# A change to a kernel

A Trainium2 kernel in Tile. Each change is traced through the code before it is run; then its result is given, and at the end why.

## The inputs

From the reference program:

~~~python
D_MODEL = 1024
BATCH = 1
SEQ = 1024
DEPTH = 1
DEC_BATCH = 8
DEC_SEQ = 16
PAST_LEN = 1024
CHUNK = 64
Q_BLOCK = 128
M_EXPAND = 2
D_INNER = M_EXPAND * D_MODEL
M_HEADDIM = 64
M_HEADS = D_INNER // M_HEADDIM
M_GROUPS = 8
M_HPG = M_HEADS // M_GROUPS
D_STATE = 128
CONV_K = 4
CONV_DIM = D_INNER + 2 * M_GROUPS * D_STATE
SSD_CHUNK = CHUNK
A_HEADS = 16
A_HEADDIM = 64
D_ATTN = A_HEADS * A_HEADDIM
IN_SIZES = (D_INNER, CONV_DIM, M_HEADS, D_ATTN, D_ATTN, D_ATTN, A_HEADS, D_ATTN, D_MODEL, D_MODEL)
D_IN = D_INNER + CONV_DIM + M_HEADS + 4 * D_ATTN + A_HEADS + 2 * D_MODEL
DN_ALPHA = (2 * DEPTH) ** 0.25
DN_BETA = (8 * DEPTH) ** -0.25
LN_EPS = 1e-5
RMS_EPS = 1e-5
kernel_name = 'hybrid_ssd_fox_stream_step'
~~~

The reference program's inputs, by name, type and shape:

~~~text
x_prompt: float32 [1, 1024, 1024]
x_sample: float32 [8, 16, 1024]
cache_k: float32 [1, 8, 1024, 16, 64]
cache_v: float32 [1, 8, 1024, 16, 64]
cache_logf: float32 [1, 8, 1024, 16]
state_ssm: float32 [1, 8, 32, 64, 128]
state_conv: float32 [1, 8, 3, 4096]
w_in: float32 [1, 1024, 12336]
conv_w: float32 [1, 4, 4096]
conv_b: float32 [1, 4096]
dt_bias: float32 [1, 32]
a_log: float32 [1, 32]
d_skip: float32 [1, 32]
mnorm_w: float32 [1, 2048]
b_f: float32 [1, 16]
b_merge: float32 [1, 2048]
w_br_m: float32 [1, 2048, 1024]
w_br_a: float32 [1, 1024, 1024]
w_out: float32 [1, 1024, 1024]
ln_g: float32 [1, 1024]
ln_b: float32 [1, 1024]
~~~

## The kernel

This version passes the check below. Parts that the changes do not touch are left out, as marked.

~~~python
from contextlib import ExitStack
import numpy as np
import concourse.bacc as bacc
import concourse.bass as bass
import concourse.tile as tile
from concourse import mybir
from concourse._compat import with_exitstack
from concourse.bass_utils import run_bass_kernel_spmd
F32 = mybir.dt.float32
F32R = mybir.dt.float32r
BF16 = mybir.dt.bfloat16
AF = mybir.ActivationFunctionType
ALU = mybir.AluOpType
PSUM = bass.MemoryType.PSUM
DRAM = bass.MemoryType.DRAM
P = 128
D = 1024
KT = 8
SEQ = 1024
NB = 8
NS = 8
T = SEQ + P
CW = 384
# ... lines 24 to 35 left out
def in_tiles():
    order = []
    for g in range(8):
        at = {"z0": Z0 + 256 * g, "z1": Z0 + 256 * g + 128, "x0": XS0 + 256 * g, "x1": XS0 + 256 * g + 128,
              "b": B0 + 128 * g, "c": C0 + 128 * g}
        order += [(at[n], 0.5 if n[0] == "z" else None) for n in GROUP_ORDER]
    gates = [(MM0 + 128 * j, 0.5) for j in range(8)] + [(MA0 + 128 * j, 0.5) for j in range(8)]
    order += gates[:GATES_SSD]
    for hp in range(8):
# ... lines 45 to 48 left out
CONST_COLS = {}
def constants():
    i = np.arange(P)
    st, t = i // 16, i % 16
    same = st[:, None] == st[None, :]
    parts = {
        "tri": i[:, None] <= i[None, :],
        "bd": same & (i[:, None] <= i[None, :]),
        "smask": st[:, None] == np.arange(8)[None, :],
# ... lines 58 to 61 left out
        "bdgt": same & (i[:, None] > i[None, :]),
    }
    out = []
    for group in (parts, late):
        at = 0
        for n, a in group.items():
            CONST_COLS[n] = (at, a.shape[1])
            at += a.shape[1]
        out.append(np.ascontiguousarray(np.concatenate(list(group.values()), 1).astype(np.float32)))
    return out
def masks():
# ... lines 73 to 81 stand in the diff
        self.gen, self.wait, self.later = None, 0.0, []
    def start(self, gen):
        self.drain()
        self.gen, self.wait = gen, 1.0
    def step(self):
        try:
            self.wait += next(self.gen)
        except StopIteration:
            self.gen = None
    def tick(self):
        for item in self.later[:]:
# ... lines 93 to 99 left out
    def after(self, ticks, fn):
        self.later.append([ticks, fn])
    def drain(self):
        while self.gen is not None:
            self.step()
        while self.later:
            self.later.pop(0)[1]()
@with_exitstack
def trunk_step(ctx: ExitStack, tc: tile.TileContext, I, O):
    nc = tc.nc
    ve, ac, po, te, sy = nc.vector, nc.scalar, nc.gpsimd, nc.tensor, nc.sync
    dr = ctx.enter_context(tc.tile_pool(name="dr", bufs=1, space=DRAM))
    ps = ctx.enter_context(tc.tile_pool(name="ps", bufs=1, space=PSUM))
    cp = ctx.enter_context(tc.tile_pool(name="cp", bufs=1))
    wp = ctx.enter_context(tc.tile_pool(name="wp", bufs=2))
    flow = Flow()
    def pt(tag, name):
        return ps.tile([P, 512], F32, tag=tag, name=name, bufs=2)
    banks = ["d"]
    def bank(name):
        banks.append(banks.pop(0))
        return pt(banks[-1], name)
    def ch(c):
        return slice(c * CW, (c + 1) * CW)
    ym_d = dr.tile([16, P, T], F32, name="ym_d")
# ... lines 125 to 140 stand in the diff
    epst = cp.tile([P, 1], F32, name="epst")
    todo = [(I["wdtf"], None, KT * 48)]
    todo += [(I["wt"][i], scale, 1024) for i, (_, scale) in enumerate(in_tiles())]
    todo += [(I["wbr"][i], None, 1024) for i in range(24)]
    todo += [(I["w_out"][k], 0.5, 1024) for k in range(2)]
    raws, ready, count = [], [], [0]
    def fetch():
        if todo:
            src, scale, cols = todo.pop(0)
            i = count[0]
            count[0] += 1
            raw = wp.tile([P, 1024], F32, tag="wr", name=f"wr{i}")
            with tc.high_priority(6000 if i > 1 else 0):
                sy.dma_start(raw[:, :cols], src)
            raws.append((i, raw, scale, cols))
    def split(more=True):
        if not raws:
            return
        i, raw, scale, cols = raws.pop(0)
        hi = wp.tile([P, 1024], F32R, tag="wh", name=f"wh{i}")
        lo = wp.tile([P, 1024], F32R, tag="wl", name=f"wl{i}")
        with tc.high_priority(6000):
            if scale is None:
                ac.copy(hi[:, :cols], raw[:, :cols])
                po.tensor_tensor(lo[:, :cols], raw[:, :cols], hi[:, :cols].bitcast(F32), ALU.subtract)
            else:
                ac.mul(hi[:, :cols], raw[:, :cols], scale)
                ve.scalar_tensor_tensor(lo[:, :cols], raw[:, :cols], scale, hi[:, :cols].bitcast(F32),
                                        ALU.mult, ALU.subtract)
        ready.append((hi, lo))
        if more:
            fetch()
    def next_w():
        w = ready.pop(0)
        split()
        return w
    def passes(out, n, wcol, rhs):
        for k in range(n):
            wh, wl = wcol(k)
            xh, xl = rhs(k)
            te.matmul(out, wh, xh, start=(k == 0), stop=False)
            te.matmul(out, wh, xl, start=False, stop=False)
            te.matmul(out, wl, xh, start=False, stop=(k == n - 1))
# ... lines 184 to 186 left out
    def x_slots(name):
        return [(xp.tile([P, KT, CW], F32R, tag=f"xhi{c}", name=f"{name}h{c}"),
                 xp.tile([P, KT, CW], F32R, tag=f"xlo{c}", name=f"{name}l{c}")) for c in range(NCH)]
    def dense(rhs, evac, m=P):
        hi, lo = next_w()
        for c in range(NCH):
            d = bank(f"d{count[0]}_{c}")[:m, :CW]
# ... lines 194 to 196 left out
    X = x_slots("x")
    ssd_stack = ExitStack()
    s1 = ssd_stack.enter_context(tc.tile_pool(name="s1", bufs=1))
# ... lines 200 to 205 left out
    ones = s1.tile([P, 32], F32, name="ones")
# ... lines 207 to 209 left out
    cst = s1.tile([P, ncol], F32, name="cst")
    ceo = s1.tile([P, 2, 4, 2, 16], F32, name="ceo")
    def C(n):
        at, w = CONST_COLS[n]
        return cst[:, at:at + w]
    spa = ssd_stack.enter_context(tc.tile_pool(name="spa", bufs=1))
    lazy = {}
    pro_stack = ExitStack()
    pp = pro_stack.enter_context(tc.tile_pool(name="pp", bufs=1))
    dbf = pp.tile([48, 1], F32, name="dbf")
# ... lines 220 to 232 stand in the diff
    def CP(n):
        at, w = CONST_COLS[n]
        return cpro[:, at:at + w]
    fetch()
    split(more=False)
    ve.memset(sgn[0:32, :], 1.0)
    ve.memset(sgn[32:48, :], -1.0)
    for c in range(NCH):
        for h in range(4):
            k = slice(2 * h, 2 * h + 2)
            xr = pp.tile([P, 2, CW], F32, tag="xr", name=f"xr{c}_{h}", bufs=4)
            sy.dma_start(xr[:], I["xT"][c][:, k, :])
            ac.copy(X[c][0][:, k, :], xr[:])
            ve.tensor_tensor(X[c][1][:, k, :], xr[:], X[c][0][:, k, :].bitcast(F32), ALU.subtract)
        if c == 0:
            sy.dma_start(dbf[:], I["dtfb"])
    fetch()
    sy.dma_start(ident[:], I["ident"])
    sy.dma_start(cst[:], I["const"])
    sy.dma_start(cpro[:], I["const2"])
    sy.dma_start(alog[:], I["a_log"].to_broadcast([P, 32]))
    sy.dma_start(dsk[:], I["d_skip"].to_broadcast([P, 32]))
    sy.dma_start(mcol[:], I["mnorm"])
# ... lines 256 to 262 stand in the diff
    dense(X, evac_dtf, m=48)
    def tables():
        po.memset(ones[:], 1.0)
        po.memset(fones[:], 1.0)
# ... lines 267 to 274 stand in the diff
        ve.tensor_scalar(cw[:], cw[:], 0.5, None, ALU.mult)
        ve.tensor_scalar(cb[:], cb[:], 0.5, None, ALU.mult)
        ac.activation(alog[:], alog[:], AF.Exp)
        yield 1
        tp = pt("t", "dtft")
        for b in range(9):
            te.transpose(tp[:, b * 48:(b + 1) * 48], dtf[:, b * P:(b + 1) * P], ident[0:48, 0:48])
        W9 = 9 * 48
        u, e, s, s2, pl = (pp.tile([P, W9], F32, name=n) for n in ("u", "e", "s", "s2", "pl"))
        ve.tensor_copy(u[:], tp[:, :W9])
        ac.activation(e[:], u[:], AF.Abs)
        ac.activation(e[:], e[:], AF.Exp, scale=-1.0)
        ve.tensor_scalar(s[:], e[:], 2.0, None, ALU.add)
        ve.reciprocal(s[:], s[:])
        ve.tensor_tensor(s[:], s[:], e[:], ALU.mult)
        ve.tensor_tensor(s2[:], s[:], s[:], ALU.mult)
        ve.tensor_scalar(pl[:], s2[:], 1.0 / 17, 1.0 / 15, ALU.mult, ALU.add)
        for n in (13, 11, 9, 7, 5, 3, 1):
            ve.tensor_tensor(pl[:], pl[:], s2[:], ALU.mult)
            ve.tensor_scalar(pl[:], pl[:], 1.0 / n, None, ALU.add)
        ve.tensor_tensor(pl[:], pl[:], s[:], ALU.mult)
        ve.tensor_scalar(u[:], u[:], 0.0, None, ALU.max)
        ve.scalar_tensor_tensor(u[:], pl[:], 2.0, u[:], ALU.mult, ALU.add)
        uv = u[:].rearrange("p (b c) -> p b c", c=48)
        ve.tensor_copy(dtm[:], uv[:, :, 0:32])
        ve.scalar_tensor_tensor(catm[:, :, 0:32], dtm[:], -1.0,
                                alog[:, None, :].to_broadcast([P, 9, 32]), ALU.mult, ALU.mult)
        ve.tensor_scalar(catm[:, :, 32:48], uv[:, :, 32:48], -1.0, None, ALU.mult)
        sy.dma_start(O["logf"], catm[:, :, 32:48])
        yield 8
        ve.memset(sfx[:, SEQ:SEQ + 1], 0.0)
        for q in range(1, -1, -1):
            d = pt("u", f"sfx{q}")
            for j in range(4):
                te.matmul(d[:, j * P:(j + 1) * P], clf[:, 4 * q + j, :], CP("trige"), start=True, stop=True)
            for j in range(3, -1, -1):
                b = 4 * q + j
                ve.tensor_scalar(sfx[:, b * P:(b + 1) * P], d[:, j * P:(j + 1) * P],
                                 sfx[:, (b + 1) * P:(b + 1) * P + 1], None, ALU.add)
            yield 4
        po.tensor_scalar(nsf[:], sfx[:, 1:SEQ + 1], -1.0, None, ALU.mult)
        sy.dma_start(cs_d[:, 0:SEQ], nsf[:])
        yield 20
        cf = catm[:].rearrange("p b c -> p (b c)")
        q1 = pt("y", "q1")
        te.matmul(q1[:, :384], C("tri"), cf[:, :384], start=True, stop=True)
# ... lines 321 to 326 stand in the diff
        te.matmul(q2[:, :384], CP("trigt"), cf[:, :384], start=True, stop=True)
        te.matmul(q2[:, 384:432], CP("bdgt"), cf[:, 384:432], start=True, stop=True)
        q2v = q2[:, :432].rearrange("p (b c) -> p b c", c=48)
        ac.activation(wdt[:], q2v[:, :, 0:32], AF.Exp)
        ma = pp.tile([P, 8, 32], F32, name="ma")
        ve.tensor_tensor(ma[:], catm[:, 8:9, 0:32].to_broadcast([P, 8, 32]),
                         C("smask")[:, :, None].to_broadcast([P, 8, 32]), ALU.mult)
        yield 2
# ... lines 335 to 340 stand in the diff
        te.matmul(q4[:, :256], fones[:], ma[:].rearrange("p b h -> p (b h)"), start=True, stop=True)
        ac.activation(eas[:], q4[:, :256].rearrange("p (b h) -> p b h", h=32), AF.Exp)
        yield 2
        for c in range(NCH):
            d = pt("t", f"fm{c}")
            for j in range(3):
                b = 3 * c + j
                te.matmul(d[:48, j * P:(j + 1) * P], catm[:, b, :], C("tri") if b < 8 else C("bd"),
# ... lines 349 to 366 stand in the diff
            raw = spa.tile([P, PAD + 256 + 8 * SW], F32, tag="raw", name=f"raw{name}_{c}", bufs=5)
            acc = spa.tile([P, CW], F32, tag="acc", name=f"acc{name}_{c}", bufs=16)
            n = CW if c < 2 else 256
            w3, bias = cw[:, ct, 3:4], cb[:, ct:ct + 1]
            if c == 0:
                po.memset(raw[:, 0:PAD], 0.0)
            else:
                po.tensor_copy(raw[:, 0:PAD], raws_[-1][:, CW:CW + PAD])
            ac.copy(raw[:, PAD:PAD + n], d[:, :n])
            ac.activation(acc[:], d, AF.Identity, bias=bias, scale=w3)
            parts = [(acc[:, :n], lambda j: raw[:, j:j + n])]
            if c == 2:
                sv = raw[:, PAD + 256:].rearrange("p (b w) -> p b w", w=SW)
                po.tensor_copy(sv[:, :, 0:3], sconv.rearrange("p (b w) -> p b w", w=3))
                ac.copy(sv[:, :, 3:], d[:, 256:].rearrange("p (b w) -> p b w", w=16))
                parts.append((acc[:, 256:].rearrange("p (b w) -> p b w", w=16), lambda j: sv[:, :, j:j + 16]))
                po.tensor_copy(nconv[:, 0:3], raw[:, 256:259])
                po.tensor_copy(nconv[:, 3:].rearrange("p (b w) -> p b w", w=3), sv[:, :, 16:])
            for a, src in parts:
                for j in range(3):
                    ve.scalar_tensor_tensor(a, src(j), cw[:, ct, j:j + 1], a, ALU.mult, ALU.add)
            ac.activation(raw[:, :CW], acc[:], AF.Tanh)
            ve.scalar_tensor_tensor(acc[:], raw[:, :CW], 1.0, acc[:], ALU.add, ALU.mult)
            raws_.append(raw)
            out.append(acc)
        dense(X, evac)
        return out
    def silu_dense(pool, tag, name, bufs, whole=None):
        out = []
        def evac(c, d):
            if whole is None:
                z = pool.tile([P, CW], F32, tag=tag, name=f"{name}_{c}", bufs=bufs)[:]
# ... lines 399 to 401 left out
            ve.scalar_tensor_tensor(z, z, 1.0, d, ALU.add, ALU.mult)
            out.append(z)
        dense(X, evac)
        return out
    def group_dense(g):
# ... lines 407 to 409 left out
        ct = dict(x0=(2 * g, 0), x1=(2 * g + 1, 1), b=(16 + g, 2), c=(24 + g, 3))
        r = {}
        for n in GROUP_ORDER:
            if n[0] == "z":
                r[n] = silu_dense(spa, "z", f"z{g}{n}", 9)
            else:
                i, at = ct[n]
                r[n] = conv_dense(i, f"{g}{n}", sconv[:, at, :], nconv[:, at, :])
        sy.dma_start(O["conv"][g], nconv[:])
        return r
    def group(g, r):
# ... lines 421 to 424 left out
        hs = slice(4 * g, 4 * g + 4)
        Y = 2.25
        st = {"S": None}
        xdt, wx, bt, Sb, mm, ces, yps, cbms = {}, {}, {}, {}, {}, {}, {}, {}
        sqs = sp.tile([P, 3, CW], F32, tag="sqs", name=f"sqs{g}", bufs=1)
        def transp(b):
            c, js = b // 3, slice(b % 3 * P, (b % 3 + 1) * P)
            tp = pt("t", f"tp{g}_{b}")
            for i in range(2):
                te.transpose(tp[:, i * P:(i + 1) * P], xs[i][c][:, js], ident[:])
            te.transpose(tp[:, 256:384], Bf[c][:, js], ident[:])
# ... lines 436 to 444 left out
            parts = sp.tile([P, 768], F32R, tag="parts", name=f"parts{g}", bufs=1)
# ... lines 446 to 452 left out
        def stack():
            stk = sp.tile([112, 4, 384], F32R, tag="stk", name=f"stk{g}", bufs=1)
            src = up_d[g].rearrange("(q i t) c -> i t q c", q=4, i=2)
# ... lines 456 to 461 left out
        def cbt(c):
            cbp = pt("t", f"cb{g}_{c}")
            for j in range(3):
                js = slice(j * P, (j + 1) * P)
# ... lines 466 to 473 left out
        def states(c):
            blks = range(3 * c, min(3 * c + 3, 8))
            dS = []
            for j, b in enumerate(blks):
                if j % 2 == 0:
                    d = pt("u", f"dS{g}_{b}")
                at = slice(256 * (j % 2), 256 * (j % 2) + 256)
# ... lines 481 to 484 left out
                Sn = sp.tile([P, 4, 64], F32, tag="S", name=f"S{g}_{b}", bufs=4)
# ... lines 486 to 491 left out
        def rows(c, i):
# ... lines 493 to 512 left out
        def readout(c, i):
            yp = pt("y", f"y{g}_{c}_{i}")
            for j in range(3):
                b, js = 3 * c + j, slice(j * P, (j + 1) * P)
# ... lines 517 to 552 left out
        def sample_decay(q):
            sv = s0[:].rearrange("p b (h d) -> p b h d", h=4)
            for bb in range(2 * q, 2 * q + 2):
                po.tensor_tensor(sv[:, bb], sv[:, bb],
                                 eas[:, bb, hs][:, :, None].to_broadcast([P, 4, 64]), ALU.mult)
        def sample_state(h, stk):
            sv = s0[:].rearrange("p (h q i) c -> p h i q c", h=2, i=2)
            for i in range(2):
                up = pt("u", f"up{g}_{h}_{i}")
                rows_ = slice(64 * i, 64 * i + 48)
                for q in range(2):
                    te.matmul(up[:, 256 * q:256 * q + 256], stk[rows_, 2 * h + q, 0:128],
                              stk[rows_, 2 * h + q, 128:384], start=True, stop=True)
                part = sv[:, h, i]
                ve.tensor_tensor(part, part, up[:].rearrange("p (q c) -> p q c", q=2), ALU.add)
        rows(0, 0)
        rows(0, 1)
        for c in range(NCH):
            for j in range(3):
                transp(3 * c + j)
                yield Y
                if c and j == 0:
                    for i in range(2):
                        readout(c - 1, i)
                        rows(c, i)
                        yield Y
            cbt(c)
            yield Y
            if c == 2:
                stk = stack()
                sample_out()
                yield Y
            decay(c, 0)
            yield Y
# ... lines 587 to 590 left out
            yield Y
            decay(c, 1)
            yield Y
        readout(2, 0)
        yield Y
        readout(2, 1)
        yield Y
        for h in range(2):
            sample_state(h, stk)
            yield Y
        sy.dma_start(O["ssm_s"][g], s0[:])
        sy.dma_start(O["ssm_p"][g], st["S"][:])
        pss = pt("u", f"ss{g}")
        for c in range(NCH):
            te.matmul(pss[32 * c:32 * c + 32, :CW], ones[:], sqs[:, c, :], start=True, stop=True)
        srow = sp.tile([P, CW], F32, tag="yt", name=f"srow{g}", bufs=2)
        ac.copy(srow[:96, :], pss[:96, :CW])
        for c in range(NCH):
            sy.dma_start(ss_d[g:g + 1, ch(c)], srow[32 * c:32 * c + 1, :])
    def gate_dense(j, pool, tag, bufs):
        def evac(c, d):
            t = pool.tile([P, CW], F32, tag=tag, name=f"gate{j}_{c}", bufs=bufs)
            ac.activation(t[:], d, AF.Tanh, bias=bcol[:, j:j + 1])
            sy.dma_start(gate_d[j][:, ch(c)], t[:])
        dense(X, evac)
    def halves(c):
        n = CW if c < 2 else 256
        return slice(0, n), slice(c * CW, c * CW + n)
    def pair_dense(hp):
        fp = lazy["fp"]
# ... lines 621 to 627 stand in the diff
                tp = pt("y", f"vt{hp}_{c}")
                for j in range(3):
                    te.transpose(tp[:, j * P:(j + 1) * P], vf[:, j * P:(j + 1) * P], ident[:])
                ac.copy(vt[:, 3 * c:3 * c + 3, :], tp[:, :CW].rearrange("p (b d) -> p b d", b=3))
            flow.after(2, turn)
        dense(X, evac_v)
        gs = r["gs"] = fp.tile([P, T], F32, tag="gs", name=f"gs{hp}", bufs=2)
        silu_dense(fp, None, None, None, whole=gs)
        qst = r["qst"] = [fp.tile([P, SEQ], F32R, tag=f"qst{e}", name=f"qst{hp}_{e}", bufs=1) for e in range(2)]
        qbd = r["qbd"] = fp.tile([P, 8, 2, 16], F32, tag="qbd", name=f"qbd{hp}", bufs=2)
        po.memset(qbd[:], 0.0)
        def evac_q(c, d):
            a, b = halves(c)
            for e in range(2):
                hr = slice(64 * e, 64 * e + 64)
                lr = slice(64 - 64 * e, 128 - 64 * e)
                ac.copy(qst[e][hr, b], d[hr, a])
                ve.tensor_tensor(qst[e][lr, b], d[hr, a], qst[e][hr, b].bitcast(F32), ALU.subtract)
                if c == 2:
                    ve.tensor_copy(qbd[hr, :, e, :], d[hr, 256:].rearrange("p (b w) -> p b w", w=16))
        dense(X, evac_q)
        kh = r["kh"] = [fp.tile([P, SEQ], F32R, tag=f"kh{e}", name=f"kh{hp}_{e}", bufs=1) for e in range(2)]
        kl = r["kl"] = [fp.tile([P, SEQ], F32R, tag=f"kl{e}", name=f"kl{hp}_{e}", bufs=1) for e in range(2)]
# ... lines 651 to 657 stand in the diff
                po.tensor_copy(knew[:], kf[:, 256:])
            for e in range(2):
                hr = slice(64 * e, 64 * e + 64)
                lr = slice(64 - 64 * e, 128 - 64 * e)
                ac.copy(kh[e][hr, b], d[hr, a])
                ve.tensor_tensor(kl[e][hr, b], d[hr, a], kh[e][hr, b].bitcast(F32), ALU.subtract)
                sy.dma_start(kh[e][lr, b].bitcast(F32), kh[e][hr, b].bitcast(F32))
                sy.dma_start(kl[e][lr, b].bitcast(F32), kl[e][hr, b].bitcast(F32))
        dense(X, evac_k)
# ... lines 667 to 722 stand in the diff
                for j in range(m):
                    te.transpose(tp[:, j * P:(j + 1) * P], prob[:, (b0 + j) * P:(b0 + j + 1) * P], ident[:])
                src = tp[:, :m * P].rearrange("p (b d) -> p b d", b=m)
                if (i + turn) % 2:
                    ac.copy(PT[:, b0:b0 + m, :], src)
# ... lines 728 to 766 stand in the diff
            if i == 2:
                te.matmul(sps[:, :P], ident_bf[:], mask_bf[:, half, :], start=True, stop=False)
            kc = kvs.pop(0) if i < 2 else None
            for j in range(4):
                ql = qbd[:, 4 * half + j].rearrange("p e q -> p (e q)")
# ... lines 772 to 782 stand in the diff
                s["o"] = pt("u", f"so{hp}_{half}")
            vc = kvs.pop(0)
            for kb in range(4 * part, (4, 9)[part]):
                for j in range(4):
                    rhs = vc[:, j, (kb % 4) * P:(kb % 4) * P + P] if kb < 8 else vt[:, 8, :]
# ... lines 788 to 794 stand in the diff
            te.transpose(tp[:, :P], st[half]["os"][:], ident[:])
            tv = tp[:, :P].rearrange("p (b e q) -> p b e q", b=4, e=2)
            gv = gs[:, SEQ + 64 * half:SEQ + 64 * half + 64].rearrange("p (b q) -> p b q", b=4)
# ... lines 798 to 848 stand in the diff
    pro_stack.close()
    lazy["spb"] = ssd_stack.enter_context(tc.tile_pool(name="spb", bufs=1))
    for g in range(1, 8):
        flow.start(group(g - 1, r))
        r = group_dense(g)
    flow.start(group(7, r))
    for j in range(GATES_SSD):
        gate_dense(j, spa, "z", 9)
    flow.drain()
# ... lines 858 to 870 stand in the diff
    mg = ExitStack()
    accp = mg.enter_context(tc.tile_pool(name="accp", bufs=1))
    acc = accp.tile([P, 8, T], F32, name="acc")
    m2 = ExitStack()
    mp = m2.enter_context(tc.tile_pool(name="mp", bufs=1))
    ssr = mp.tile([P, 72], F32, name="ssr")
    sy.dma_start(ssr[:], ss_d[:].rearrange("g t -> (g t)").rearrange("(p j) -> p j", p=P))
    ac.activation(ssr[:], ssr[:], AF.Sqrt, bias=epst[:], scale=1.0 / 256)
    ve.reciprocal(ssr[:], ssr[:])
    sy.dma_start(rs_d[:].rearrange("g t -> (g t)").rearrange("(p j) -> p j", p=P), ssr[:])
    rb = {}
    def load_rows(src_y, kts, slots, norm):
        for i, kt in enumerate(kts):
            y = mp.tile([P, T], F32, tag="yr", name=f"yr{norm}{kt}", bufs=2)
            sy.dma_start(y[:], src_y[kt])
            if norm:
                g = kt // 2
                if kt % 2 == 0 or not rb:
                    rb[0] = mp.tile([P, T], F32, tag="rsb", name=f"rsb{kt}", bufs=1)
                    sy.dma_start(rb[0][:], rs_d[g:g + 1, :].to_broadcast([P, T]))
                ve.scalar_tensor_tensor(y[:], y[:], mcol[:, kt:kt + 1], rb[0][:], ALU.mult, ALU.mult)
            for c in range(NCH):
                h, l = slots[c][0][:, i, :], slots[c][1][:, i, :]
                ac.copy(h, y[:, ch(c)])
                ve.tensor_tensor(l, y[:, ch(c)], h.bitcast(F32), ALU.subtract)
            yield 3
    def a_slots(name):
        return [(mp.tile([P, 4, CW], F32R, tag=f"ahi{c}", name=f"{name}h{c}"),
                 mp.tile([P, 4, CW], F32R, tag=f"alo{c}", name=f"{name}l{c}")) for c in range(NCH)]
    def quarter(slots, evac):
        for u in range(4):
            wh, wl = next_w()
            for jj in range(2):
                for c in range(NCH):
                    d = bank(f"dq{count[0]}_{jj}_{c}")[:, :CW]
                    at = jj * 512
                    passes(d, 4, lambda k: (wh[:, at + k * P:at + k * P + P], wl[:, at + k * P:at + k * P + P]),
# ... lines 908 to 914 left out
    for j in range(GATES_SSD + GATES_FOX, 16):
        gate_dense(j, mp, "gt", 4)
# ... lines 917 to 919 left out
    quarter(A0, lambda j, c, d: ac.copy(acc[:, j, ch(c)], d))
# ... lines 921 to 923 left out
    whole(B0s, lambda j, c, d: ve.tensor_tensor(acc[:, j, ch(c)], acc[:, j, ch(c)], d, ALU.add))
    flow.drain()
    gt = {}
    def gate_in(j, c):
        t = mp.tile([P, CW], F32, tag="gt", name=f"g{j}_{c}", bufs=4)
        sy.dma_start(t[:], gate_d[j][:, ch(c)])
        return t
    def evac_m(j, c, d):
        a = acc[:, j, ch(c)]
        t = gate_in(j, c)
        ve.tensor_tensor(a, a, d, ALU.add)
        ve.scalar_tensor_tensor(a, t[:], 1.0, a, ALU.add, ALU.mult)
# ... lines 936 to 954 left out
        raw = wp.tile([P, 1024], F32, tag="wr", name=f"wor{k}")
# ... lines 956 to 964 left out
    for c in range(NCH):
# ... lines 966 to 972 left out
        for j in range(3):
            b = 3 * c + j
            js = slice(j * P, (j + 1) * P)
            r = op.tile([P, D], F32, tag="r", name=f"r{b}", bufs=3)
            w = 512 if b < 8 else 256
            st = op.tile([P, 4, 6], F32, tag="st", name=f"st{b}", bufs=2)
# ... lines 979 to 997 left out
def host_inputs(a):
    f = {k: np.asarray(v) for k, v in a.items()}
    c = np.ascontiguousarray
    I = {}
# ... lines 1002 to 1005 left out
    def cols(m, at, n=P):
# ... lines 1007 to 1012 left out
    def half(m):
# ... lines 1014 to 1039 left out
def host_outputs(r):
# ... lines 1041 to 1045 left out
    kp, ks = heads(r["k"])
# ... lines 1047 to 1059 left out
    I = {n: nc.dram_tensor(f"in_{n}", a.shape, mybir.dt.from_np(a.dtype), kind="ExternalInput").ap()
         for n, a in arrays.items()}
# ... lines 1062 to 1066 left out
~~~

## The check

Each version is built for the chip and then run in the instruction-level simulator with its race detector on. The run must end, and the outputs must be finite and agree with the reference within bounds. A version can fail by a data race, a semaphore race, a deadlock, NaN or inf, wrong values, a read of memory that it has not written, or a refusal by the build. The simulator fills memory that was never written with NaN and refuses most reads of bytes that still belong to an earlier tile. Tile gives a tile its slot at its first write; tiles of one tag take their slots in the order in which the code first writes them, while other ready work may be reordered; a deadlock over slots is found when the kernel is built.

## Change 1, to the kernel above

~~~diff
--- before.py
+++ after.py
@@ -73,9 +73,10 @@
     i = np.arange(P)
     st, t = i // 16, i % 16
     b4, q = i // 32, i % 16
-    out = [i[None, :] > i[:, None]]
+    out = []
     for half in range(2):
         out.append(~((st[None, :] == (4 * half + b4)[:, None]) & (t[None, :] <= q[:, None])))
+    out += [np.ones((P, P), bool), i[:, None] > i[None, :], np.zeros((P, P), bool)]
     return np.ascontiguousarray(np.stack([np.where(m, BIG, 0.0) for m in out], 1).astype(np.float32))
 class Flow:
     def __init__(self):
@@ -125,16 +126,15 @@
     ya_d = dr.tile([8, P, T], F32, name="ya_d")
     ss_d = dr.tile([8, T], F32, name="ss_d")
     rs_d = dr.tile([8, T], F32, name="rs_d")
-    cp_d = dr.tile([16, SEQ], F32, name="cp_d")
+    mn_d = dr.tile([8, 4, 2, 256], F32, name="mn_d")
     cs_d = dr.tile([P, SEQ + P], F32, name="cs_d")
     up_d = dr.tile([8, P, 768], F32, name="up_d")
     ac_d = dr.tile([32, T], F32, name="ac_d")
-    rc_d = dr.tile([8, 16, P], F32, name="rc_d")
+    rc_d = dr.tile([8, 4, 2, 256], F32, name="rc_d")
     gate_d = dr.tile([16, P, T], F32, name="gate_d")
     ident = cp.tile([P, P], F32, name="ident")
     ident_bf = cp.tile([P, P], BF16, name="ident_bf")
-    mask_bf = cp.tile([P, 2, P], BF16, name="mask_bf")
-    pmask = cp.tile([P, P], F32, name="pmask")
+    ckt = cp.tile([P, 8, 16], F32, name="ckt")
     dcol = cp.tile([P, 16], F32, name="dcol")
     mcol = cp.tile([P, 16], F32, name="mcol")
     bcol = cp.tile([P, 16], F32, name="bcol")
@@ -220,13 +220,13 @@
     sgn = pp.tile([48, 1], F32, name="sgn")
     alog = pp.tile([P, 32], F32, name="alog")
     dsk = pp.tile([P, 32], F32, name="dsk")
-    mk = pp.tile([P, 3, P], F32, name="mk")
     clf = pp.tile([P, 8, P], F32, name="clf")
     sfx = pp.tile([P, SEQ + 1], F32, name="sfx")
     nsf = pp.tile([P, SEQ], F32, name="nsf")
     catm = pp.tile([P, 9, 48], F32, name="catm")
     dtf = pp.tile([48, T], F32, name="dtf")
-    ff = pp.tile([16, T], F32, name="ff")
+    ff = pp.tile([16, P], F32, name="ff")
+    pre = pp.tile([P, 8, 16], F32, name="pre")
     acf = pp.tile([32, T], F32, name="acf")
     cpro = pp.tile([P, I["const2"].shape[1]], F32, name="cpro")
     fones = pp.tile([P, P], F32, name="fones")
@@ -256,7 +256,6 @@
     sy.dma_start(bcol[:], I["b_merge"])
     sy.dma_start(cw[:], I["conv_w"])
     sy.dma_start(cb[:], I["conv_b"])
-    sy.dma_start(mk[:], I["masks"])
     sy.dma_start(clf[:], I["cache_logf"])
     def evac_dtf(c, d):
         ve.tensor_scalar(dtf[:, ch(c)], d, dbf[:, 0:1], sgn[:, 0:1], ALU.add, ALU.mult)
@@ -267,8 +266,6 @@
         po.memset(ceo[:], 0.0)
         po.memset(epst[:], EPS)
         ac.copy(ident_bf[:], ident[:])
-        ac.copy(mask_bf[:], mk[:, 1:3, :])
-        ac.copy(pmask[:], mk[:, 0, :])
         ve.tensor_copy(dcol[0:64, :], dsk[0:64, :].rearrange("p (c e) -> p c e", e=2)[:, :, 0])
         ve.tensor_copy(dcol[64:128, :], dsk[64:128, :].rearrange("p (c e) -> p c e", e=2)[:, :, 1])
         ve.tensor_scalar(bcol[:], bcol[:], 0.5, None, ALU.mult)
@@ -321,6 +318,7 @@
         te.matmul(q1[:, 384:432], C("bd"), cf[:, 384:432], start=True, stop=True)
         q1v = q1[:, :432].rearrange("p (b c) -> p b c", c=48)
         ve.tensor_scalar(nacum[:], q1v[:, :, 0:32], -1.0, None, ALU.mult)
+        ve.tensor_copy(ckt[:], q1v[:, 0:8, 32:48])
         ac.activation(xac[:], q1v[:, 8, 0:32], AF.Exp)
         yield 2
         q2 = pt("y", "q2")
@@ -335,6 +333,10 @@
         q3 = pt("y", "q3")
         te.matmul(q3[:, :384], fones[:], cf[:, :384], start=True, stop=True)
         q3v = q3[:, :384].rearrange("p (b c) -> p b c", c=48)
+        ve.memset(pre[:, 0, :], 0.0)
+        for b in range(1, 8):
+            ve.tensor_tensor(pre[:, b, :], pre[:, b - 1, :], q3v[:, b - 1, 32:48], ALU.add)
+        ve.tensor_tensor(ckt[:], ckt[:], pre[:], ALU.add)
         ac.activation(ea[:], q3v[:, :, 0:32], AF.Exp)
         yield 2
         q4 = pt("y", "q4")
@@ -349,18 +351,12 @@
                           start=True, stop=True)
             ac.copy(acf[:, ch(c)], d[0:32, :CW])
             sy.dma_start(ac_d[:, ch(c)], acf[:, ch(c)])
-            for j in range(3):
-                b = 3 * c + j
-                bs = slice(b * P, (b + 1) * P)
-                if 0 < b < 8:
-                    ve.tensor_scalar(ff[:, bs], d[32:48, j * P:(j + 1) * P], ff[:, b * P - 1:b * P], None, ALU.add)
-                else:
-                    ve.tensor_copy(ff[:, bs], d[32:48, j * P:(j + 1) * P])
+            if c == 2:
+                ve.tensor_copy(ff[:], d[32:48, 256:384])
             yield 3
-        sy.dma_start(cp_d[:], ff[:, :SEQ])
         csv = cs_d[:].rearrange("(hp b e) k -> hp b e k", b=8, e=2)
         for b in range(8):
-            sy.dma_start(csv[:, b, :, SEQ:], ff[:, SEQ:])
+            sy.dma_start(csv[:, b, :, SEQ:], ff[:])
     def conv_dense(ct, name, sconv, nconv):
         out, raws_ = [], []
         def evac(c, d):
@@ -621,7 +617,7 @@
         r = {}
         vt = r["vt"] = fp.tile([P, 9, P], F32, tag="vt", name=f"vt{hp}", bufs=2)
         def evac_v(c, d):
-            vf = fp.tile([P, CW], F32, tag="kv1", name=f"vf{hp}_{c}", bufs=4)
+            vf = fp.tile([P, CW], F32, tag="kv1", name=f"vf{hp}_{c}", bufs=3)
             ac.copy(vf[:], d)
             sy.dma_start(O["v"][hp][:, ch(c)], vf[:])
             def turn():
@@ -651,7 +647,7 @@
         knew = r["knew"] = fp.tile([P, P], F32, tag="knew", name=f"knew{hp}", bufs=2)
         def evac_k(c, d):
             a, b = halves(c)
-            kf = fp.tile([P, CW], F32, tag="kv1", name=f"kf{hp}_{c}", bufs=4)
+            kf = fp.tile([P, CW], F32, tag="kv1", name=f"kf{hp}_{c}", bufs=3)
             ac.copy(kf[:], d)
             sy.dma_start(O["k"][hp][:, ch(c)], kf[:])
             if c == 2:
@@ -667,56 +663,106 @@
         return r
     def pair(hp, r):
         fp = lazy["fp"]
+        X_ = mybir.AxisListType.X
         vt, gs, qst, qbd, kh, kl, knew = (r[n] for n in ("vt", "gs", "qst", "qbd", "kh", "kl", "knew"))
-        cbias = []
-        for e in range(2):
-            t = fp.tile([P, SEQ], F32, tag="cbias", name=f"cbias{hp}_{e}", bufs=2)
-            h = 2 * hp + e
-            sy.dma_start(t[:], cp_d[h:h + 1, :].to_broadcast([P, SEQ]))
-            cbias.append(t)
-        rsum = fp.tile([P, 8, 2], F32, tag="rsum", name=f"rsum{hp}", bufs=2)
+        rsum = fp.tile([P, 4, 16], F32, tag="rsum", name=f"rsum{hp}", bufs=1)
         def kv(src, name):
             t = fp.tile([P, 4, 512], F32, tag="kv", name=name, bufs=2)
             sy.dma_start(t[:], src)
             return t
         kvs = [kv(I["cache_k"][hp, 0, i], f"kc{hp}_0_{i}") for i in range(2)]
-        def reduce_to(prob, ks, sps, bias, mn, i):
-            ve.tensor_tensor_reduce(prob[:, ks], sps, bias, scale=1.0, scalar=3.0e38, op0=ALU.add, op1=ALU.min,
-                                    accum_out=mn[:, i:i + 1])
-        def softmax(prob, n, mn, k, sums):
-            at = 0
-            if k > 1:
-                ve.tensor_reduce(mn[:, 3:4], mn[:, 0:k], mybir.AxisListType.X, ALU.min)
-                at = 3
-            ac.activation(prob[:, :n], prob[:, :n], AF.Exp, bias=mn[:, at:at + 1], scale=-1.0, accum_out=sums)
-        def new_rows(name):
-            return (fp.tile([P, T], F32, tag="prob", name=f"p{name}", bufs=3),
-                    fp.tile([P, 4], F32, tag="mn", name=f"mn{name}", bufs=6))
-        def scores(qb, e):
-            prob, mn = new_rows(f"{hp}_{qb}_{e}")
-            n = (qb + 1) * P
-            ql = qst[e][:, qb * P:(qb + 1) * P]
-            last = fp.tile([P, P], F32, tag="last", name=f"last{hp}_{qb}_{e}", bufs=2)
-            po.tensor_tensor(last[:], cbias[e][:, n - P:n], pmask[:], ALU.add)
-            pieces = 0
-            for k0 in range(0, n, 512):
-                wr = min(512, n - k0)
-                w = max(256, wr)
-                sps = pt("t", f"s{hp}_{qb}_{e}_{k0}")
-                te.matmul(sps[:, :w], ql, kh[e][:, k0:k0 + w], start=True, stop=False)
-                te.matmul(sps[:, :w], ql, kl[e][:, k0:k0 + w], start=False, stop=True)
-                full = min(wr, n - P - k0)
-                if full:
-                    ks = slice(k0, k0 + full)
-                    reduce_to(prob, ks, sps[:, :full], cbias[e][:, ks], mn, pieces)
-                    pieces += 1
-                if k0 + wr == n:
-                    reduce_to(prob, slice(n - P, n), sps[:, wr - P:wr], last[:], mn, pieces)
-                    pieces += 1
-            softmax(prob, n, mn, pieces, rsum[:, qb, e:e + 1])
-            return prob
+        S, minr, mb = {}, {}, {}
+        def rows_of(j):
+            tag, n = ("st8", 8) if j == 3 else ("st6", 6)
+            if j == 0:
+                for e in range(2):
+                    S[0, e] = S[1, e][:, 4:6, :]
+                return
+            for e in range(2):
+                t = fp.tile([P, n, 256], F32, tag=tag, name=f"st{hp}_{j}_{e}", bufs=2)
+                S[j, e] = t[:, 0:2 * j + 2, :] if j > 1 else t
+        def scores(j, i):
+            if i == 0:
+                rows_of(j)
+            qs = slice(256 * j, 256 * j + 256)
+            for e in range(2):
+                h = 2 * hp + e
+                sps = pt("t", f"s{hp}_{j}_{e}_{i}")
+                for x in range(2):
+                    ks = slice((2 * i + x) * P, (2 * i + x + 1) * P)
+                    o = sps[:, 256 * x:256 * x + 256]
+                    te.matmul(o, kh[e][:, ks], qst[e][:, qs], start=True, stop=False)
+                    te.matmul(o, kl[e][:, ks], qst[e][:, qs], start=False, stop=True)
+                for x in range(2):
+                    kb = 2 * i + x
+                    o, col = sps[:, 256 * x:256 * x + 256], ckt[:, kb, h:h + 1]
+                    if i == j:
+                        at = 2 + 1 - x
+                        ve.scalar_tensor_tensor(S[j, e][:, kb, :], o, col,
+                                                mask_bf[:, at:at + 2, :].rearrange("p a q -> p (a q)"),
+                                                ALU.add, ALU.add)
+                    else:
+                        ac.activation(S[j, e][:, kb, :], o, AF.Identity, bias=col)
+            if i == 0:
+                S[j, "f"] = fp.tile([P, 2, 256], F32, tag="fold", name=f"fm{hp}_{j}", bufs=1)
+            for e in range(2):
+                f = S[j, "f"][:, e, :]
+                for kb in (2 * i, 2 * i + 1)[i == 0:]:
+                    ve.tensor_tensor(f, S[j, e][:, 0, :] if kb == 1 else f, S[j, e][:, kb, :], ALU.min)
+        def turn(f, out, op, name):
+            t = fp.tile([P, 256], F32, tag="turn", name=f"t{name}", bufs=1)
+            ve.transpose(t[:], f)
+            ve.tensor_reduce(out, t[:].rearrange("p (b k) -> p b k", k=32), X_, op)
+        def across(src, m, op, name):
+            tp = pt("y", f"ac{name}{hp}")
+            te.transpose(tp[:m, :P], src, ident[:])
+            row = fp.tile([64, 32], F32, tag="row", name=f"row{name}{hp}", bufs=2)
+            ve.tensor_reduce(row[:m, :], tp[:m, :P].rearrange("p (g q) -> p q g", g=4), X_, op)
+            return row
+        def mins(j, at, unit):
+            if unit not in minr:
+                minr[unit] = fp.tile([P, 2, 16], F32, tag="minr", name=f"minr{hp}_{unit}", bufs=2)
+            for e in range(2):
+                turn(S[j, "f"][:, e, :], minr[unit][:, at, 8 * e:8 * e + 8], ALU.min, f"m{hp}_{j}_{e}")
+        def share(unit, js):
+            n, j0 = len(js), js[0]
+            row = across(minr[unit][:, 0:n, :].rearrange("p j b -> p (j b)"), 16 * n, ALU.min, f"m{unit}_")
+            sy.dma_start(mn_d[hp, j0:j0 + n].rearrange("j e (b q) -> (j e b) q", q=32), row[:16 * n, :])
+            t = fp.tile([P, 2 if unit == "a" else 1, 2, 256], F32, tag="mb" if unit == "b" else "mb2",
+                        name=f"mb{hp}_{unit}", bufs=1)
+            sy.dma_start(t[:, 0:n], mn_d[hp, j0:j0 + n].rearrange("j e q -> (j e q)")[None].to_broadcast([P, 512 * n]))
+            for i, j in enumerate(js):
+                mb[j] = t[:, i]
+        def weights(j, part, parts):
+            n = 2 * j + 2
+            k0, k1 = n * part // parts, n * (part + 1) // parts
+            for e in range(2):
+                w = S[j, e][:, k0:k1, :]
+                eng = ve if j < 2 else po
+                eng.tensor_tensor(w, w, mb[j][:, e, None, :].to_broadcast([P, k1 - k0, 256]), ALU.subtract)
+                ac.activation(w, w, AF.Exp, scale=-1.0)
+        def values(j, part=0, parts=1):
+            n = 2 * j + 2
+            if part == 0:
+                S[j, "o"] = pt("u", f"o{hp}_{j}")
+            o = S[j, "o"]
+            for kb in range(n * part // parts, n * (part + 1) // parts):
+                q0 = P if kb == n - 1 else 0
+                for e in range(2):
+                    te.matmul(o[64 * e:64 * e + 64, q0:256], vt[:, kb, 64 * e:64 * e + 64], S[j, e][:, kb, q0:256],
+                              start=(kb == 0), stop=(kb == n - 1))
+            if part == parts - 1:
+                qs = slice(256 * j, 256 * j + 256)
+                ve.tensor_tensor(gs[:, qs], gs[:, qs], o[:, :256], ALU.mult)
+        def sums(j):
+            n = 2 * j + 2
+            for e in range(2):
+                f = fp.tile([P, 256], F32, tag="sfold", name=f"fs{hp}_{j}_{e}", bufs=1)
+                for kb in range(1, n):
+                    po.tensor_tensor(f[:], S[j, e][:, 0, :] if kb == 1 else f[:], S[j, e][:, kb, :], ALU.add)
+                turn(f[:], rsum[:, j, 8 * e:8 * e + 8], ALU.add, f"s{hp}_{j}_{e}")
         def turned(prob, nb, name, turn):
-            PT = fp.tile([P, 9, P], F32, tag="PT", name=f"PT{name}", bufs=3)
+            PT = fp.tile([P, 9, P], F32, tag="st6", name=f"PT{name}", bufs=2)
             for i, b0 in enumerate(range(0, nb, 4)):
                 m = min(4, nb - b0)
                 tp = pt("y", f"tp{name}_{b0}")
@@ -728,39 +774,27 @@
                 else:
                     ve.tensor_copy(PT[:, b0:b0 + m, :], src)
             return PT
-        def values(qb, PTs):
-            o = pt("u", f"o{hp}_{qb}")
-            for kb in range(qb + 1):
-                for e in range(2):
-                    te.matmul(o[64 * e:64 * e + 64, :P], vt[:, kb, 64 * e:64 * e + 64], PTs[e][:, kb, :],
-                              start=(kb == 0), stop=(kb == qb))
-            qs = slice(qb * P, (qb + 1) * P)
-            ve.tensor_tensor(gs[:, qs], gs[:, qs], o[:, :P], ALU.mult)
-        rows = [(qb, e) for qb in range(8) for e in range(2)]
-        probs, PTs = {}, {}
-        for i in range(len(rows) + 4):
-            if i < len(rows):
-                probs[i] = scores(*rows[i])
-                yield YF
-            if 0 <= i - 2 < len(rows):
-                qb, e = rows[i - 2]
-                PTs[i - 2] = turned(probs.pop(i - 2), qb + 1, f"{hp}_{qb}_{e}", e)
-                yield YF
-            if i >= 4 and i % 2 == 1 and i - 5 < len(rows):
-                values(rows[i - 5][0], (PTs.pop(i - 5), PTs.pop(i - 4)))
-                yield YF
-        ve.reciprocal(rsum[:], rsum[:])
-        yield YF
+        def reduce_to(prob, ks, sps, bias, mn, i):
+            ve.tensor_tensor_reduce(prob[:, ks], sps, bias, scale=1.0, scalar=3.0e38, op0=ALU.add, op1=ALU.min,
+                                    accum_out=mn[:, i:i + 1])
+        def softmax(prob, mn, sums):
+            ve.tensor_reduce(mn[:, 3:4], mn[:, 0:3], X_, ALU.min)
+            ac.activation(prob[:], prob[:], AF.Exp, bias=mn[:, 3:4], scale=-1.0, accum_out=sums)
         st = {}
-        def s_bias(half):
+        biases = {}
+        def s_bias(half, i):
+            if (half, i) in biases or half > 1:
+                return
             r0 = hp * 16 + half * 8
-            t = fp.tile([P, T], F32, tag="sbias", name=f"sb{hp}_{half}", bufs=1)
-            sy.dma_start(t[:], cs_d[r0:r0 + 8, None, :].to_broadcast([8, 16, T]))
-            return t
+            w = 512 if i < 2 else P
+            t = biases[half, i] = fp.tile([P, w], F32, tag="sbias", name=f"sb{hp}_{half}_{i}", bufs=2)
+            sy.dma_start(t[:], cs_d[r0:r0 + 8, None, 512 * i:512 * i + w].to_broadcast([8, 16, w]))
         def s_scores(half, i):
             if i == 0:
-                prob, mn = new_rows(f"s{hp}_{half}")
-                st[half] = dict(prob=prob, mn=mn, bias=s_bias(half))
+                prob = fp.tile([P, T], F32, tag="st8", name=f"ps{hp}_{half}", bufs=2)
+                mn = fp.tile([P, 4], F32, tag="mn", name=f"mns{hp}_{half}", bufs=4)
+                st[half] = dict(prob=prob, mn=mn)
+            s_bias(half, i)
             s = st[half]
             w = 512 if i < 2 else P
             sps = pt("t", f"ss{hp}_{half}_{i}")
@@ -772,11 +806,15 @@
                 te.matmul(sps[32 * j:32 * j + 32, :w], ql, kc[:, j, :] if i < 2 else knew[:],
                           start=(i < 2), stop=True)
             ks = slice(512 * i, 512 * i + w)
-            reduce_to(s["prob"], ks, sps[:, :w], s["bias"][:, ks], s["mn"], i)
+            reduce_to(s["prob"], ks, sps[:, :w], biases[half, i][:], s["mn"], i)
             if i == 2:
                 s["sums"] = fp.tile([P, 1], F32, tag="ssum", name=f"ssum{hp}_{half}", bufs=2)
-                softmax(s["prob"], T, s["mn"], 3, s["sums"][:])
+                softmax(s["prob"], s["mn"], s["sums"][:])
                 ve.reciprocal(s["sums"][:], s["sums"][:])
+            if i == 0:
+                s_bias(half, 1)
+            elif half == 0 or i == 1:
+                s_bias(half + (i == 2), (i + 1) % 3)
         def s_values(half, part):
             s = st[half]
             if part == 0:
@@ -788,7 +826,7 @@
                     te.matmul(s["o"][32 * j:32 * j + 32, :P], s["PT"][:, kb, 32 * j:32 * j + 32], rhs,
                               start=(kb == 0), stop=(kb == 8))
             if part == 1:
-                s["os"] = fp.tile([P, P], F32, tag="os", name=f"os{hp}_{half}", bufs=2)
+                s["os"] = fp.tile([P, P], F32, tag="os", name=f"os{hp}_{half}", bufs=1)
                 ve.tensor_scalar(s["os"][:], s["o"][:, :P], s["sums"][:, 0:1], None, ALU.mult)
         def s_out(half):
             tp = pt("y", f"sot{hp}_{half}")
@@ -798,51 +836,72 @@
             for e in range(2):
                 hr = slice(64 * e, 64 * e + 64)
                 ve.tensor_tensor(gv[hr], gv[hr], tv[hr, :, e, :], ALU.mult)
-        s_scores(0, 0)
-        kvs.append(kv(I["cache_k"][hp, 1, 0], f"kc{hp}_1_0"))
-        yield YS
-        s_scores(0, 1)
-        kvs.append(kv(I["cache_k"][hp, 1, 1], f"kc{hp}_1_1"))
-        yield YS
-        s_scores(0, 2)
-        rt = pt("y", f"rt{hp}")
-        te.transpose(rt[:16, :P], rsum[:].rearrange("p b e -> p (b e)"), ident[:])
-        rts = fp.tile([16, P], F32, tag="rts", name=f"rts{hp}", bufs=2)
-        ac.copy(rts[:], rt[:16, :P])
-        sy.dma_start(rc_d[hp], rts[:])
-        yield YS
-        s_scores(1, 0)
-        kvs.append(kv(I["cache_v"][hp, 0, 0], f"vc{hp}_0_0"))
-        yield YS
-        st[0]["PT"] = turned(st[0]["prob"], 9, f"s{hp}_0", 0)
-        yield YS
-        s_scores(1, 1)
-        kvs.append(kv(I["cache_v"][hp, 0, 1], f"vc{hp}_0_1"))
-        yield YS
-        s_scores(1, 2)
-        rb = fp.tile([P, 8, P], F32, tag="sbias", name=f"rb{hp}", bufs=1)
-        for e in range(2):
-            sy.dma_start(rb[64 * e:64 * e + 64, :, :],
-                         rc_d[hp].rearrange("(b e) q -> e b q", e=2)[e][None].to_broadcast([64, 8, P]))
-        yield YS
-        s_values(0, 0)
-        kvs.append(kv(I["cache_v"][hp, 1, 0], f"vc{hp}_1_0"))
-        yield YS
-        st[1]["PT"] = turned(st[1]["prob"], 9, f"s{hp}_1", 1)
-        yield YS
-        s_values(0, 1)
-        kvs.append(kv(I["cache_v"][hp, 1, 1], f"vc{hp}_1_1"))
-        yield YS
-        po.tensor_tensor(gs[:, :SEQ], gs[:, :SEQ], rb[:].rearrange("p b q -> p (b q)"), ALU.mult)
-        s_out(0)
-        yield YS
-        s_values(1, 0)
-        yield YS
-        s_values(1, 1)
-        yield YS
-        s_out(1)
+        def more_k(half, i):
+            kvs.append(kv(I["cache_k"][hp, half, i], f"kc{hp}_{half}_{i}"))
+        def more_v(half, i):
+            kvs.append(kv(I["cache_v"][hp, half, i], f"vc{hp}_{half}_{i}"))
+        def turn_s(half):
+            st[half]["PT"] = turned(st[half]["prob"], 9, f"s{hp}_{half}", half)
+        def norms():
+            row = across(rsum[:].rearrange("p j b -> p (j b)"), 64, ALU.add, "s")
+            ve.reciprocal(row[:], row[:])
+            sy.dma_start(rc_d[hp].rearrange("j e (b q) -> (j e b) q", q=32), row[:])
+            for i in range(2):
+                rb = S["rb", i] = fp.tile([P, 2, 256], F32, tag="sbias", name=f"rb{hp}_{i}", bufs=2)
+                for e in range(2):
+                    sy.dma_start(rb[64 * e:64 * e + 64],
+                                 rc_d[hp][2 * i:2 * i + 2, e, :][None].to_broadcast([64, 2, 256]))
+        def normed():
+            for i in range(2):
+                qs = slice(512 * i, 512 * i + 512)
+                po.tensor_tensor(gs[:, qs], gs[:, qs], S["rb", i][:].rearrange("p j q -> p (j q)"), ALU.mult)
+        s_bias(0, 0)
+        plan = [
+            (0.0, (scores, 3, 0)),
+            (1.3, (scores, 3, 1)),
+            (2.6, (scores, 3, 2)),
+            (3.9, (scores, 3, 3)),
+            (5.2, (scores, 1, 0), (mins, 3, 0, "b")),
+            (6.5, (scores, 1, 1)),
+            (7.2, (share, "b", (3,))),
+            (7.8, (scores, 0, 0), (mins, 1, 1, "a"), (mins, 0, 0, "a")),
+            (10.5, (weights, 3, 0, 4)),
+            (11.5, (share, "a", (0, 1))),
+            (12.0, (weights, 3, 1, 4)),
+            (13.5, (weights, 3, 2, 4), (values, 3, 0, 4)),
+            (15.0, (weights, 3, 3, 4), (values, 3, 1, 4)),
+            (15.6, (weights, 1, 0, 1), (weights, 0, 0, 1)),
+            (16.5, (values, 3, 2, 4)),
+            (18.0, (values, 3, 3, 4)),
+            (18.5, (values, 1)),
+            (19.2, (values, 0), (sums, 3)),
+            (19.9, (scores, 2, 0)),
+            (21.1, (scores, 2, 1)),
+            (22.3, (scores, 2, 2), (mins, 2, 0, "c")),
+            (23.5, (s_scores, 0, 0), (more_k, 1, 0), (sums, 1), (sums, 0)),
+            (24.8, (s_scores, 0, 1), (more_k, 1, 1)),
+            (26.0, (share, "c", (2,))),
+            (27.0, (s_scores, 0, 2)),
+            (28.5, (s_scores, 1, 0), (more_v, 0, 0), (weights, 2, 0, 3)),
+            (30.0, (s_scores, 1, 1), (more_v, 0, 1), (weights, 2, 1, 3)),
+            (31.5, (s_scores, 1, 2), (weights, 2, 2, 3)),
+            (32.5, (values, 2, 0, 3)),
+            (34.0, (values, 2, 1, 3)),
+            (35.5, (values, 2, 2, 3), (sums, 2)),
+            (36.5, (turn_s, 0)),
+            (38.5, (turn_s, 1)),
+            (40.0, (s_values, 0, 0), (more_v, 1, 0)),
+            (41.5, (s_values, 0, 1), (more_v, 1, 1), (norms,)),
+            (43.5, (s_values, 1, 0), (s_out, 0)),
+            (45.0, (s_values, 1, 1), (normed,)),
+            (46.5, (s_out, 1)),
+        ]
+        for i, (at, *fns) in enumerate(plan):
+            if i:
+                yield at - plan[i - 1][0]
+            for fn, *args in fns:
+                fn(*args)
         sy.dma_start(ya_d[hp], gs[:])
-    YF, YS = 0.55, 1.4
     flow.start(tables())
     r = group_dense(0)
     flow.drain()
@@ -858,13 +917,18 @@
     ssd_stack.close()
     fox_stack = ExitStack()
     lazy["fp"] = fp = fox_stack.enter_context(tc.tile_pool(name="fp", bufs=1))
+    mask_bf = fp.tile([P, 5, P], BF16, name="mask_bf")
+    for at, n in ((0, 2), (2, 3)):
+        mk = fp.tile([P, n, P], F32, tag="sbias", name=f"mk{at}", bufs=2)
+        sy.dma_start(mk[:], I["masks"][:, at:at + n, :])
+        po.tensor_copy(mask_bf[:, at:at + n, :], mk[:])
     r = pair_dense(0)
     for hp in range(1, 8):
         flow.start(pair(hp - 1, r))
         r = pair_dense(hp)
     flow.start(pair(7, r))
     for j in range(GATES_SSD, GATES_SSD + GATES_FOX):
-        gate_dense(j, fp, "kv1", 4)
+        gate_dense(j, fp, "kv1", 3)
     flow.drain()
     fox_stack.close()
     banks += ["t", "y", "u"]
~~~

### Trace

1. Hunks, in order.
- `masks()`: the list becomes half 0, half 1, ones, strict lower, zeros, giving [128, 5, 128].
- DRAM: `cp_d` goes, `mn_d` comes, and `rc_d` becomes [8, 4, 2, 256].
- `cp`: `mask_bf` and `pmask` go, `ckt` [128, 8, 16] comes. `pp`: `mk` goes, `ff` shrinks, `pre` comes.
- `tables()`: `ckt` is filled from `q1v`, then `pre` is added from `q3v`. `ff` is now the last block only.
- `kv1` goes from 4 to 3 buffers.
- `pair`: scores are now transposed (keys on partitions). New tags are `st8` 2, `st6` 2, `fold` 1, `turn` 1, `row` 2, `minr` 2, `mb` 1, `mb2` 1, `sfold` 1. `PT` moves to `st6`, the sample `prob` to `st8`, `sbias` gets 2 buffers, `os` 1.
- A timed `plan` replaces the straight calls.
- `mask_bf` is loaded in `fp` through two `sbias` tiles.

2. Masks. Does the orientation fit? With i == j, x = 0 takes `at` = 3, which is (strict lower, zeros): key 2j is masked where key index > query index in the first 128 queries and open in the second. x = 1 takes `at` = 2, which is (ones, strict lower): key block 2j+1 is closed to the first half and triangular for the second. This is causal. The sample path reads `mask_bf[:, half, :]` with half 0 or 1, and `out` places those first. The two loads cover 0:2 and 2:5 before `pair(0)` starts.

3. Bias. `q1` gives the inclusive sum inside each block. `pre` is 0 for block 0, then adds `q3v[:, b - 1, 32:48]` for b = 1..7, so blocks 0..6 are read, all inside the 384 columns written. Each vector instruction has at most one PSUM input. `ckt[:, kb, h:h+1]` is one value per key partition, which is the layout that both `scalar_tensor_tensor` and the activation bias need. `cs_d` columns from SEQ on still come from block 8: at c = 2 that is d columns 256:384. The bias values agree with the old `ff`.

4. PSUM in `scores`. Two x groups share one bank, and the x = 1 start clears the has_written bits of x = 0. The Trainium skill's PSUM page says that only bits are cleared, not data. Group x = 0 has already stopped, since both its matmuls come earlier, so nothing is lost. In `values` the two heads write partitions 0:64 and 64:128, different quadrants, so each start touches its own bits. The last kb writes only columns 128:256; the omitted half has weight zero.

5. Minima. `ve.transpose` swaps within 32x32 blocks, and the reduce over 32 leaves, at partition 32g+a, column b, the group-g minimum for query 32b+a. `across` transposes to rows (j e b) and reduces over g = 4. The DRAM view `j e (b q) -> (j e b) q` matches. For unit a, n = 2: 32 rows. For the sums, 64 rows. The shapes hold. The fold for i = 0 starts at kb = 1 from S[.., 0], so its first read is of written data.

6. Slots of `st8`. S[3,0] and S[3,1] fill both. Their last readers are `values(3, 3, 4)` at 18.0 and `sums(3)` at 19.2. The next `st8` tile is the sample `prob` at 23.5. Every reader comes earlier in code and needs nothing from 23.5 on. This one is free.

7. Slots of `st6`. The first tiles are `st{hp}_1_0` and `st{hp}_1_1` at 5.2. S[0, e] is `S[1, e][:, 4:6, :]`, so blocks j = 1 and j = 0 live in the same two tiles. The next tiles of the tag are `st{hp}_2_0` and `st{hp}_2_1`, first written by `(scores, 2, 0)` at 19.9, in slots that must be released by then. Who still reads the old pair? `values` for 1 and 0 are at 18.5 and 19.2. However, `(sums, 1), (sums, 0)` stand at 23.5, after all of `scores(2, ...)`. A tile is released only after all its accessors, so the first write of `st_2_0` waits for the Pool adds of `sums(1)` e = 0 and `sums(0)` e = 0, which the code writes later. Likewise `st_2_1` waits for e = 1. By itself this could be met by reordering ready work. The question is whether those adds can become ready first.

8. Follow `sums(1)`. For e = 0, `fs{hp}_1_0` takes the sole `sfold` slot after `sums(3)`, and the adds read S[1,0] blocks 0..3. That can run. Its reader is `turn(f[:], ...)`, which writes a tile of tag `turn`, bufs=1. For e = 1, `fs{hp}_1_1` needs that same `sfold` slot, so it needs the `turn` of e = 0 to have executed. `fs_0_0` and `fs_0_1` queue behind in the same tag.

9. Order within tag `turn`. Code order is: mins 3, mins 1, mins 0, the two turns of `sums(3)`, then `(mins, 2, 0, "c")` at 22.3, and only then the turns of `sums(1)` and `sums(0)` at 23.5. Tiles of one tag are first written in code order, so the `sums(1)` e = 0 turn comes after both `mins(2)` turns. Those execute `ve.transpose(t[:], f)` with f = `S[2, "f"][:, e, :]`, the fold over S[2, e] for all six key blocks.

10. Close the chain:
- writing S[2,0] needs `st_1_0` released, hence the `sums(0)` e = 0 adds (S[0,0] is part of that tile);
- those need `sfold` after `fs_1_1`, hence after `fs_1_0` has been read by its turn;
- that turn needs tag `turn` after `mins(2)` e = 0 and e = 1;
- `mins(2)` e = 0 needs the fold of S[2,0], which has not been written.
This is a cycle. The e = 1 side closes too: S[2,1] needs the `sums(1)` e = 1 adds, which need `fs_1_0` turned, which needs `mins(2)` e = 1. Freeing more engines or reordering cannot cut it, because every link is a data dependency or a one-buffer tag order. It arises already for hp = 0.

11. Remaining places. `share` for "c" uses `mb2` after unit a's reads in `weights(1)` and `weights(0)` at 15.6, so it is clear. `fold` bufs=1: fm_1 comes after `mins(3)` at 5.2, where `scores(1,0)` is written first in code and creates `fm_1` before `mins(3)` reads `fm_3`. Is this a further cycle? `mins(3)` turns need fm_3, its own `turn` slot and a `minr` slot, all ready, so it can run ahead of the fold write. The same holds for fm_0 before `mins(1)`: `turn` order is mins 3, mins 1, mins 0, with no back edge. Late readers alone are therefore survivable; only step 10 closes on itself. The `sbias` tiles are prefetched one ahead with two slots, and their readers come in order. The total space in `fp` is not formed here.

12. Weighing. Mask, bias, minima and PSUM use hold on the printed lines. The `st6`/`sfold`/`turn` cycle exists on every schedule and is met when slots are assigned, before anything runs. The forecast is a deadlock over slots, found in the build.

Verdict before the run: it deadlocks (chance of passing: 4 in 100).

### Result

The version deadlocked.

~~~text
DeadlockException: Deadlock detected!
Tile qbd2_11648 (needed by I-11649, InstMemset from kernel.py::634) is waiting for a slot of tag 'qbd' of pool 'fp' (bufs=2); all of that tag's slots are held by qbd0_9922, qbd1_10645.
Tile kc0_1_0_10670 (needed by I-10671, InstDMACopy from kernel.py::671) is waiting for a slot of tag 'kv' of pool 'fp' (bufs=2); all of that tag's slots are held by kc0_0_0_10154, kc0_0_1_10156.
Tile sb0_0_2_10708 (needed by I-10709, InstDMACopy from kernel.py::791) is waiting for a slot of tag 'sbias' of pool 'fp' (bufs=2); all of that tag's slots are held by sb0_0_0_10158, sb0_0_1_10668.
Tile st0_2_0_10561 (needed by I-10568, InstActivation from kernel.py::705) is waiting for a slot of tag 'st6' of pool 'fp' (bufs=2); all of that tag's slots are held by st0_1_0_10278, st0_1_1_10279.
Tile fs0_1_1_10679 (needed by I-10680, InstTensorTensor from kernel.py::762) is waiting for a slot of tag 'sfold' of pool 'fp' (bufs=1); all of that tag's slots are held by fs0_1_0_10672.
Tile s0_2_0_1_10592 (needed by I-10593, InstMatmult from kernel.py::694) is waiting for a slot of tag 't' of pool 'ps' (bufs=2); all of that tag's slots are held by s0_2_0_0_10563, s0_2_1_0_10570.
Tile wh63_10867 (needed by I-10869, InstTensorCopy from kernel.py::164) is waiting for a slot of tag 'wh' of pool 'wp' (bufs=2); all of that tag's slots are held by wh61_10406, wh62_10647.
Tile wr65_11147 (needed by I-11148, InstDMACopy from kernel.py::154) is waiting for a slot of tag 'wr' of pool 'wp' (bufs=2); all of that tag's slots are held by wr63_10651, wr64_10871.
Tile qst1_0_10643 (needed by I-10744, InstTensorCopy from kernel.py::640) is waiting for a slot of tag 'qst0' of pool 'fp' (bufs=1); all of that tag's slots are held by qst0_0_9920.
Tile d64_2_10807 (needed by I-10808, InstMatmult from kernel.py::181) is waiting for a slot of tag 'd' of pool 'ps' (bufs=2); all of that tag's slots are held by d64_0_10653, d64_1_10748.
[cut]
~~~

## Trying a fix

Step 10 already found this cycle: `st0_2_0` waits for `st0_1_0` and `st0_1_1`, while `fs0_1_1` waits for the one `sfold` slot held by `fs0_1_0`. The plan's late `(sums, 1), (sums, 0)` entry is the fault. Both belong before `(scores, 2, 0)`.

~~~diff
--- before.py
+++ after.py
@@ -875,9 +875,9 @@
             (18.0, (values, 3, 3, 4)),
             (18.5, (values, 1)),
-            (19.2, (values, 0), (sums, 3)),
+            (19.2, (values, 0), (sums, 3), (sums, 1), (sums, 0)),
             (19.9, (scores, 2, 0)),
             (21.1, (scores, 2, 1)),
             (22.3, (scores, 2, 2), (mins, 2, 0, "c")),
-            (23.5, (s_scores, 0, 0), (more_k, 1, 0), (sums, 1), (sums, 0)),
+            (23.5, (s_scores, 0, 0), (more_k, 1, 0)),
             (24.8, (s_scores, 0, 1), (more_k, 1, 1)),
             (26.0, (share, "c", (2,))),
~~~

All readers of `st_1_0` and `st_1_1` now precede `scores(2, 0)`, and the turns of `sums(1)` and `sums(0)` precede those of `mins(2)`. Each `sfold` and `turn` wait therefore points backwards in code, with no tile added. Slots of `fold`, `sbias`, `kv` and `PT` also close on the printed lines. What remains is a fault the build never reached: values, a PSUM read after the half-width last `values` matmul, or a left-out line. Chance of passing: 85 in 100.

The patched version passed the check.

The run confirms that the moved calls cure the fault for the check, and that nothing else in the patched version fails it; the patched version was not run on a chip. No tile or buffer is added. It gives up the placing of `sums(1)` and `sums(0)` beside `s_scores(0, 0)`. `(scores, 1, 0)` still stands before `(mins, 3, 0, "b")` on the one `fold` slot; that late reader is survivable and needs no mending.

## Why change 1 failed

The given slot rule decides: tiles of one tag are first written in code order, and a slot is freed only after its old tile's last reader. When no other slot of the tag can come free, a late reader is safe only if nothing on its way waits for the new tile. Before the change, `accum_out` of the `Exp` activation gave the row sums, so no separate sum read the weights later, and neither `sfold` nor `turn` existed.

On a chip. The build stops while the instructions are being ordered, so no program exists and nothing reaches a chip.

The trace in hindsight. The forecast was right, and by the real cause; steps 7 to 10 decided it. One false phrase stands in step 10: "every link is a data dependency or a one-buffer tag order". The `st6` link is a release wait on a tag with bufs=2; the cycle is unaffected. Step 11's reading of `fold` holds: the patched version keeps that order and passes. Step 11 left the `fp` space total unformed; the pass settles it, since the patched version has the same tiles.

To carry over. When a schedule reuses a tag's slots before the old tiles' last readers in code, check that those readers can run early, following every tag they pass through, whatever its number of buffers (here `sfold` and `turn`), for an earlier-written tile that needs the new data.
